# A change to a kernel

A Trainium2 kernel in Tile. Each change is traced through the code before it is run; then its result is given, and at the end why.

## The inputs

From the reference program:

~~~python
D_MODEL = 1024
BATCH = 1
SEQ = 512
DEPTH = 2
N_MIXERS = 4
HEAD_DIM = 64
N_HEADS_GROUP = D_MODEL // (N_MIXERS * HEAD_DIM)
GROUP_WIDTH = N_HEADS_GROUP * HEAD_DIM
MIX_WIDTH = N_MIXERS * GROUP_WIDTH
Q_BLK = 128
GRID_W = 64
NA_ROWS = 8
NA_COLS = 16
DIFF_QK_DIM = HEAD_DIM // 2
DIL_PATTERNS = ((128, 1), (512, 4), (2048, 16))
MLA_Q_RANK = D_MODEL // 4
MLA_KV_RANK = D_MODEL // 8
MLA_NOPE = HEAD_DIM
MLA_ROPE = HEAD_DIM // 2
MLA_V = HEAD_DIM
ROPE_THETA = 10000.0
T5_BUCKETS = 32
T5_MAX_DIST = 1024
T5_HEADS = 2 * N_HEADS_GROUP
D_FF = ((8 * D_MODEL + 3 * 256 - 1) // (3 * 256)) * 256
IN_WIDTH = 9 * GROUP_WIDTH + MLA_Q_RANK + MLA_KV_RANK + MLA_ROPE
EPS = 1e-6
kernel_name = 'hybrid_parallel_heads_encoder'
_drawn_inputs = setup_inputs
def setup_inputs(seed: int = 0) -> dict:
    key = jax.random.key(seed)
    ks = jax.random.split(key, 17)
    H = N_HEADS_GROUP
    def nrm(k, shape, scale):
        return jax.random.normal(k, shape, jnp.float32) * scale
    return {
        'x': nrm(ks[0], (BATCH, SEQ, D_MODEL), 1.0),
        'attn_norm': 1.0 + nrm(ks[1], (DEPTH, D_MODEL), 0.05),
        'w_in': nrm(ks[2], (DEPTH, D_MODEL, IN_WIDTH), D_MODEL ** -0.5),
        'na_rpb': nrm(ks[3], (DEPTH, H, 2 * NA_ROWS - 1, 2 * NA_COLS - 1), 0.1),
        'diff_lambda': nrm(ks[4], (DEPTH, 4, DIFF_QK_DIM), 0.1),
        'diff_subln': 1.0 + nrm(ks[5], (DEPTH, HEAD_DIM), 0.05),
        'mla_q_norm': 1.0 + nrm(ks[6], (DEPTH, MLA_Q_RANK), 0.05),
        'w_uq': nrm(ks[7], (DEPTH, MLA_Q_RANK, H * (MLA_NOPE + MLA_ROPE)), MLA_Q_RANK ** -0.5),
        'mla_kv_norm': 1.0 + nrm(ks[8], (DEPTH, MLA_KV_RANK), 0.05),
        'w_ukv': nrm(ks[9], (DEPTH, MLA_KV_RANK, H * (MLA_NOPE + MLA_V)), MLA_KV_RANK ** -0.5),
        't5_table': nrm(ks[10], (T5_BUCKETS, T5_HEADS), 0.1),
        'w_o': nrm(ks[11], (DEPTH, MIX_WIDTH, D_MODEL), MIX_WIDTH ** -0.5),
        'ffn_norm': 1.0 + nrm(ks[12], (DEPTH, D_MODEL), 0.05),
        'w_gate': nrm(ks[13], (DEPTH, D_MODEL, D_FF), D_MODEL ** -0.5),
        'w_up': nrm(ks[14], (DEPTH, D_MODEL, D_FF), D_MODEL ** -0.5),
        'w_down': nrm(ks[15], (DEPTH, D_FF, D_MODEL), D_FF ** -0.5),
        'final_norm': 1.0 + nrm(ks[16], (D_MODEL,), 0.05),
    }
def setup_inputs(seed=0):
    import zlib
    import numpy as np
    out = dict(_drawn_inputs(seed))
    spreads = {}
    factors = {'na_rpb': 5.962, 'mla_q_norm': 8.0, 'mla_kv_norm': 8.0}
    for name, (base, spread) in spreads.items():
        noise = np.random.default_rng([zlib.crc32(name.encode()), seed]).standard_normal(out[name].shape)
        drawn = base * np.exp(spread * noise) if base else spread * noise
        out[name] = __import__('jax').numpy.asarray(drawn.astype(out[name].dtype))
    for name, factor in factors.items():
        out[name] = (out[name] * factor).astype(out[name].dtype)
    return out
~~~

## The kernel

This version passes the check below. Parts that the changes do not touch are left out, as marked.

~~~python
import math
from contextlib import ExitStack
import numpy as np
import concourse.bass as bass
import concourse.tile as tile
from concourse import mybir
from concourse.masks import make_identity
from concourse._compat import with_exitstack
F32 = mybir.dt.float32
F32R = mybir.dt.float32r
AF = mybir.ActivationFunctionType
ALU = mybir.AluOpType
AX = mybir.AxisListType
PSUM = bass.MemoryType.PSUM
P = 128
D = 1024
S = 512
NL = 2
KD = D // P
DFF = 2816
KF = DFF // P
EPS = 1e-6
# ... lines 23 to 36 stand in the diff
    cst = pool("cst")
    wts = pool("wts")
# ... lines 39 to 47 stand in the diff
        made = {}
        def at(k):
            if k // 2 not in made:
                made[k // 2] = wide(f"x{nm}{k // 2}")
            return made[k // 2][:, k % 2, :]
        return at
    x = res_tiles("in")
    for k in range(KD):
        nc.sync.dma_start(x(k), xT[:, k, :])
    gn = cst.tile([P, G_N], F32, name="gn")
    nc.sync.dma_start(gn, gains)
    ident = cst.tile([P, P], F32, name="ident")
    make_identity(nc, ident)
    ones = cst.tile([P, P], F32, name="ones")
    nc.vector.memset(ones, 1.0)
    mhalf = cst.tile([P, 8], F32, name="mhalf")
    nc.vector.memset(mhalf, -0.5)
    hblk = cst.tile([P, 2], F32, name="hblk")
# ... lines 66 to 68 left out
    def slab(src, n, lo_eng, nm):
        raw = wts.tile([P, SLAB], F32, tag="raw", name=f"raw_{nm}", bufs=3)
        nc.sync.dma_start(raw[:, :n], src)
        hi = wts.tile([P, SLAB], F32R, tag="whi", name=f"whi_{nm}", bufs=2)
        lo = wts.tile([P, SLAB], F32R, tag="wlo", name=f"wlo_{nm}", bufs=2)
        nc.scalar.copy(hi[:, :n], raw[:, :n])
        step = 512 if lo_eng is nc.gpsimd else SLAB
        for c in range(0, n, step):
            c = slice(c, min(n, c + step))
            lo_eng.tensor_tensor(lo[:, c], raw[:, c], hi[:, c].bitcast(F32), op=ALU.subtract)
        return hi, lo
    def split(hi, lo, src, hi_eng=None):
        nc.scalar.copy(hi, src)
        nc.vector.tensor_tensor(lo, src, hi.bitcast(F32), op=ALU.subtract)
    def dense(pt, w, xs, wcol, first=True, last=True, n=None):
        whi, wlo = w
        nk = len(xs)
        for k in range(nk):
            nc.tensor.matmul(pt, whi[:, k, wcol], xs[k][:, 0, :], start=first and k == 0, stop=False)
            nc.tensor.matmul(pt, whi[:, k, wcol], xs[k][:, 1, :], start=False, stop=False)
        for k in range(nk):
            nc.tensor.matmul(pt, wlo[:, k, wcol], xs[k][:, 0, :], start=False, stop=last and k == nk - 1)
    def norm_inputs(x, gcol, nm):
        hs = []
        acc = cst.tile([P, S], F32, tag="ssq", name=f"ssq_{nm}", bufs=1)
# ... lines 94 to 100 left out
        for k in range(KD):
            if k == 0:
                nc.scalar.activation(acc, x(k), AF.Square)
            else:
                sq = cst.tile([P, S], F32, tag="sq", name=f"sq_{nm}{k}", bufs=2)
# ... lines 106 to 108 left out
    def inv_rms(sums, n, nm):
        pt = stat_bank(f"ms_{nm}")
        for c in range(4):
            for i, t in enumerate(sums):
                nc.tensor.matmul(pt[:, c : c + 1], t[:, c * P : (c + 1) * P], ones[:, :1],
                                 start=i == 0, stop=i == len(sums) - 1)
        col = cst.tile([P, 4], F32, tag="col", name=f"col_{nm}", bufs=4)
        nc.vector.tensor_scalar(col, pt[:, :4], 1.0 / n, EPS, op0=ALU.mult, op1=ALU.add)
        r = cst.tile([P, 4], F32, tag="rcol", name=f"rcol_{nm}", bufs=4)
        nc.gpsimd.tensor_tensor(r, col, mhalf[:, :4], op=ALU.pow)
        dg = cst.tile([P, 4, P], F32, tag="sq", name=f"dg_{nm}", bufs=2)
        nc.vector.tensor_tensor(dg, ident.unsqueeze(1).to_broadcast([P, 4, P]),
                                r.unsqueeze(2).to_broadcast([P, 4, P]), op=ALU.mult)
        pb = stat_bank(f"bc_{nm}")
        nc.tensor.matmul(pb, ones, dg.rearrange("p a b -> p (a b)"), start=True, stop=True)
        bc = cst.tile([P, S], F32, tag="bc", name=f"bc_{nm}", bufs=3)
        nc.scalar.copy(bc, pb)
        return r, bc
# ... lines 127 to 129 left out
        t = wts.tile([P, SLAB], F32, tag="raw", name=f"raw_sel{i}", bufs=3)
# ... lines 131 to 134 left out
    def spread(pt, s, order, src):
        step, off = ((128, 64), (160, 32))[order]
        w = selr[order]
        nc.tensor.matmul(pt, w[:, step * s + off : step * s + off + P], src[:, 0, :], start=True, stop=False)
        nc.tensor.matmul(pt, w[:, step * s : step * s + P], src[:, 1, :], start=False, stop=True)
# ... lines 140 to 145 left out
    oh = wts.tile([32, SLAB], F32, tag="raw", name="oh", bufs=3)
    nc.sync.dma_start(oh, onehot)
    cr = wts.tile([8, SLAB], F32, tag="raw", name="cr", bufs=3)
# ... lines 149 to 152 left out
        pt = acc_bank(f"t5_{i}")
        c = slice(i * 512, (i + 1) * 512)
        nc.tensor.matmul(pt[:8], tab, oh[:, c], start=True, stop=True)
        tbs = cst.tile([8, 512], F32, tag="sq", name=f"tbs{i}", bufs=2)
# ... lines 157 to 161 left out
    for l in range(NL):
        init = 0.8 - 0.6 * math.exp(-0.3 * l)
        sm = cst.tile([P, 2], F32, name=f"lsum{l}")
# ... lines 165 to 174 left out
    def attention(l, xsrc, x, hs, ssq, pl):
        r_col, r_bc = inv_rms([ssq], D, f"at{l}")
        wi = lambda i: w_in[l, i]
        k8 = lambda w, c: tuple(t.rearrange("p (k c) -> p k c", c=c) for t in w)
        ALL = slice(0, P)
        def st_tile(nm):
            return pl.tile([P, 2, S], F32R, tag="st", name=f"{nm}_{l}", bufs=NST)
        def in_tile(i, nm):
            w = k8(slab(wi(i), SLAB, nc.gpsimd, f"{nm}{l}"), P)
            pt = acc_bank(f"ip_{nm}{l}")
            dense(pt, w, hs, ALL)
            return pt
        def tmp(nm):
            return pl.tile([P, S], F32, tag="qf", name=f"{nm}_{l}", bufs=4)
        def pair_q(qf, nm):
            q = st_tile(f"qs_{nm}")
            nc.scalar.copy(q[0:64, 0, :], qf[0:64])
            nc.scalar.copy(q[64:128, 1, :], qf[64:128])
            nc.vector.tensor_tensor(q[64:128, 0, :], qf[0:64], q[0:64, 0, :].bitcast(F32), op=ALU.subtract)
            nc.vector.tensor_tensor(q[0:64, 1, :], qf[64:128], q[64:128, 1, :].bitcast(F32), op=ALU.subtract)
            return q
        def pair_k(kf, nm):
            ks = []
            for h in range(2):
                k = st_tile(f"ks_{nm}{h}")
                a, b = slice(64 * h, 64 * h + 64), slice(64 - 64 * h, 128 - 64 * h)
                nc.scalar.copy(k[a, 0, :], kf[a])
                nc.scalar.copy(k[b, 0, :], kf[a])
                nc.vector.tensor_tensor(k[a, 1, :], kf[a], k[a, 0, :].bitcast(F32), op=ALU.subtract)
                nc.gpsimd.tensor_tensor(k[b, 1, :], kf[a], k[a, 0, :].bitcast(F32), op=ALU.subtract)
                ks.append(k)
            return ks
        def scaled(pt, sc, bc, nm):
            t = tmp(nm)
            nc.vector.scalar_tensor_tensor(t, pt, sc, bc, op0=ALU.mult, op1=ALU.mult)
            return t
        def v_tokens(lhs, rhs, nk, col, nm):
            vh = pl.tile([P, 4, 256], F32R, tag="v", name=f"vh_{nm}{l}", bufs=4)
            vl = pl.tile([P, 4, 256], F32R, tag="v", name=f"vl_{nm}{l}", bufs=4)
# ... lines 214 to 228 left out
        def in_values(i, nm):
            wa = k8(slab(wi(i), SLAB, nc.gpsimd, f"v{nm}a{l}"), 256)
            wb = k8(slab(wi(i + 1), SLAB, nc.gpsimd, f"v{nm}b{l}"), 256)
            rhs = lambda k: tuple(t[:, k % 4, :] for t in (wa if k < 4 else wb))
            return v_tokens(hs, rhs, KD, r_col, nm)
        mix = {}
        def mix_tile(m, p):
            mix[m, p] = pl.tile([P, 2, S], F32R, tag="mix", name=f"mix{m}{p}_{l}", bufs=4)
            return mix[m, p]
        def soft(sc, bias, n, nm):
# ... lines 239 to 241 left out
            if bias is None:
                nc.vector.tensor_reduce(mx, sc, axis=AX.X, op=ALU.min)
                src = sc
            else:
                src = e[:, :n]
                nc.vector.tensor_tensor_reduce(out=src, in0=sc, in1=bias, scale=1.0, scalar=BIG,
                                               op0=ALU.add, op1=ALU.min, accum_out=mx)
            nc.scalar.activation(e[:, :n], src, AF.Exp, bias=mx, scale=-1.0, accum_out=den)
# ... lines 250 to 252 left out
        def score_bank(nm):
            return ps.tile([P, 512], F32, tag="sc", name=f"sc_{nm}", bufs=2)
        def transposed(e, dst, lo, pos):
            tp = ps.tile([P, 512], F32, tag="tp", name="tp", bufs=2)
            for j in range(4):
                nc.tensor.transpose(tp[:, j * P : (j + 1) * P], e[:, j * P : (j + 1) * P], ident)
            tv = tp.rearrange("p (j q) -> p j q", j=4)
            nc.scalar.copy(dst[:, :, pos], tv)
            nc.vector.tensor_tensor(lo[:, :, pos], tv, dst[:, :, pos].bitcast(F32), op=ALU.subtract)
        def attend(unit, v, m, p, fin):
            vh, vl = v
            for hh in range(2):
                nm = f"{m}{p}{hh}{l}"
                pv = ps.tile([P, 512], F32, tag="pv", name=f"pv_{nm}", bufs=1)
                for qp in range(2):
                    th = pl.tile([P, 4, 256], F32R, tag="PT", name=f"th_{nm}{qp}", bufs=4)
                    tl = pl.tile([P, 4, 256], F32R, tag="PT", name=f"tl_{nm}{qp}", bufs=4)
                    for qq in range(2):
                        e = unit(hh, 2 * qp + qq, f"{nm}{qp}{qq}")
                        transposed(e, th, tl, slice(qq * P, (qq + 1) * P))
                    o = pv[:, qp * 256 : (qp + 1) * 256]
                    vs = slice(p * P, (p + 1) * P)
                    for j in range(4):
# ... lines 276 to 282 stand in the diff
                r = slice(64 * hh, 64 * hh + 64)
                split(mt[r, 0, :], mt[r, 1, :], pv[r])
            return fin
        def rope_tile(nm):
# ... lines 287 to 314 stand in the diff
            nc.vector.tensor_tensor(ka[:32], ka[:32], r_bc[:32], op=ALU.mult)
            kr = pl.tile([P, S], F32R, tag="kr", name=f"krs_{l}", bufs=1)
            nc.scalar.copy(kr[0:32], ka[0:32])
# ... lines 318 to 394 stand in the diff
            def unit(hh, qb, nm):
                if hh not in tt:
                    tt[hh] = t5_tile(4 + 2 * p + hh)
                sc = score_bank(nm)
                t = slice(qb * P, (qb + 1) * P)
                nc.tensor.matmul(sc, q[:, hh, t], k[hh][:, 0, :], start=True, stop=False)
                nc.tensor.matmul(sc, q[:, hh, t], k[hh][:, 1, :], start=False, stop=True)
# ... lines 402 to 430 stand in the diff
                    tt[hh] = t5_tile(2 * p + hh)
                t = slice(qb * P, (qb + 1) * P)
# ... lines 433 to 439 stand in the diff
                nc.vector.tensor_scalar(e1, e1, r1, nlam[l], op0=ALU.mult, op1=ALU.mult)
                nc.vector.scalar_tensor_tensor(e0, e0, r0, e1, op0=ALU.mult, op1=ALU.add)
                return e0
# ... lines 443 to 449 stand in the diff
            for c in range(4):
                nc.tensor.matmul(pt[:, 2 * c : 2 * c + 2], sq[:, c * P : (c + 1) * P], hblk, start=True, stop=True)
            col = pl.tile([P, 8], F32, tag="bcol", name=f"obc{p}_{l}", bufs=2)
            nc.vector.tensor_scalar(col, pt[:, :8], 1.0 / 64, EPS, op0=ALU.mult, op1=ALU.add)
            rc = pl.tile([P, 8], F32, tag="bcol", name=f"obr{p}_{l}", bufs=2)
            nc.gpsimd.tensor_tensor(rc, col, mhalf, op=ALU.pow)
            rs = cst.tile([P, 8, 64], F32, tag="sq", name=f"obw{p}_{l}", bufs=2)
            nc.vector.tensor_copy(rs, rc.unsqueeze(2).to_broadcast([P, 8, 64]))
            pb = stat_bank(f"obb{p}{l}")
# ... lines 459 to 462 left out
            nc.vector.scalar_tensor_tensor(of, of, subg[:, l : l + 1], pb, op0=ALU.mult, op1=ALU.mult)
            mt = mix_tile(1, p)
            split(mt[:, 0, :], mt[:, 1, :], of)
# ... lines 466 to 473 left out
        def a_bias():
            raw = wts.tile([P, 4, 144], F32, tag="raw", name=f"nar_{l}", bufs=3)
            a = na_in[l]
            for h in range(4):
                nc.sync.dma_start(raw[:, h, :], bass.AP(tensor=a.tensor, offset=a.offset + 272 * h,
                                                        ap=[[1, P], [1, 144]]))
            bi = pl.tile([P, 4, 2, P], F32, tag="st", name=f"nabi_{l}", bufs=NST)
            for s in range(2):
                nc.vector.tensor_tensor(bi[:, :, s, :], nmask[:, s, :].unsqueeze(1).to_broadcast([P, 4, P]),
                                        raw[:, :, 143 - 16 * s : 15 - 16 * s if s == 0 else None : -1], op=ALU.subtract)
            rw = wts.tile([P, 4, 8, 24], F32, tag="raw", name=f"naw_{l}", bufs=3)
            a = na_ed[l]
            for r in range(8):
                nc.sync.dma_start(
                    rw[16 * r : 16 * r + 16].rearrange("p h a b -> p h (a b)"),
                    bass.AP(tensor=a.tensor, offset=a.offset + 24 * (7 - r), ap=[[4 * 368, 16], [368, 4], [1, 192]]))
            be = pl.tile([P, 4, 2, P], F32, tag="st", name=f"nabe_{l}", bufs=NST)
            for s in range(2):
# ... lines 492 to 521 stand in the diff
            bi, be = bias
            mt = mix_tile(0, p)
            place = [(0, 0), (3, 0), (0, 1), (1, 0), (1, 1), (2, 0), (2, 1), (3, 1)]
            for hh in range(2):
                nm = f"0{p}{hh}{l}"
                kk = k[hh].rearrange("p t (r j i) -> p t j r i", r=8, j=4)
                ee = []
                for b2 in range(2):
                    sc = score_bank(f"{nm}{b2}")
                    e2 = pl.tile([P, S], F32, tag="E", name=f"e_{nm}{b2}", bufs=4)
                    for bb in range(2):
                        b = 2 * b2 + bb
                        c = slice(bb * 256, (bb + 1) * 256)
                        jj = slice(b, b + 2) if b < 3 else slice(0, 4, 3)
                        lhs = q[:, hh, b * P : (b + 1) * P]
                        nc.tensor.matmul(sc[:, c], lhs, kk[:, 0, jj], start=True, stop=False)
                        nc.tensor.matmul(sc[:, c], lhs, kk[:, 1, jj], start=False, stop=True)
# ... lines 539 to 541 left out
                        bt = (bi if b < 3 else be)[:, 2 * p + hh].rearrange("p s k -> p (s k)")
                        nc.vector.tensor_tensor_reduce(out=e2[:, c], in0=sc[:, c], in1=bt, scale=1.0, scalar=BIG,
                                                       op0=ALU.add, op1=ALU.min, accum_out=mx)
                        nc.scalar.activation(e2[:, c], e2[:, c], AF.Exp, bias=mx, scale=-1.0, accum_out=den)
                        nc.vector.reciprocal(rd, den)
                        nc.vector.tensor_scalar(e2[:, c], e2[:, c], rd, None, op0=ALU.mult)
                    ee.append(e2)
                th = pl.tile([P, 8, P], F32R, tag="PT", name=f"th_{nm}", bufs=4)
                tl = pl.tile([P, 8, P], F32R, tag="PT", name=f"tl_{nm}", bufs=4)
                for g in range(2):
                    tp = ps.tile([P, 512], F32, tag="tp", name=f"tp_{nm}{g}", bufs=2)
                    for u in range(4):
                        b, s = place[4 * g + u]
                        c0 = (b % 2) * 256 + s * P
                        nc.tensor.transpose(tp[:, u * P : (u + 1) * P], ee[b // 2][:, c0 : c0 + P], ident)
                    split(th[:, 4 * g : 4 * g + 4, :].rearrange("p a b -> p (a b)"),
                          tl[:, 4 * g : 4 * g + 4, :].rearrange("p a b -> p (a b)"), tp)
                pv = ps.tile([P, 512], F32, tag="pv", name=f"pv_{nm}", bufs=1)
                pvb = pv.rearrange("p (b q) -> p b q", b=4)
                vs = slice(p * P, (p + 1) * P)
                outs = {0: slice(0, 4, 3), 1: slice(0, 2), 2: slice(1, 3), 3: slice(2, 4)}
                for n, j in enumerate((0, 2, 1, 3)):
                    o = pvb[:, outs[j], :]
                    ms = ((vh, th), (vh, tl), (vl, th))
                    for i, (vv, pp) in enumerate(ms):
                        nc.tensor.matmul(o, vv[:, j, vs], pp[:, 2 * j : 2 * j + 2, :],
                                         start=n == 0 and i == 0, stop=n == 3 and i == 2,
                                         skip_group_check=True)
# ... lines 570 to 611 stand in the diff
        for m in range(KF):
            pts = []
            for j in range(2):
                w = slab(w_gu[l, m, j], SLAB, nc.vector, f"gu{m}{j}{l}")
                w = tuple(t.rearrange("p (k c) -> p k c", c=P) for t in w)
                pt = acc_bank(f"gu{m}{j}{l}")
                dense(pt, w, hs, slice(0, P))
                pts.append(pt)
            t = lambda n: pl.tile([P, S], F32, tag=n, name=f"{n}{m}_{l}", bufs=2)
            g, u, th = t("g"), t("u"), t("th")
            nc.vector.tensor_tensor(g, pts[0], r_bc, op=ALU.mult)
            nc.scalar.activation(th, g, AF.Tanh, scale=0.5)
            nc.vector.scalar_tensor_tensor(u, pts[1], 0.5, r_bc, op0=ALU.mult, op1=ALU.mult)
            nc.vector.scalar_tensor_tensor(th, th, 1.0, g, op0=ALU.add, op1=ALU.mult)
            nc.gpsimd.tensor_tensor(u, u, th, op=ALU.mult)
            a = pl.tile([P, 2, S], F32R, tag="act", name=f"act{m}_{l}", bufs=KF)
            split(a[:, 0, :], a[:, 1, :], u)
            act.append(a)
        for m in range(KD):
            pt = acc_bank(f"dn{m}{l}")
            for i, k0 in enumerate(range(0, KF, 8)):
                n = min(8, KF - k0)
                w = slab(w_dn[l, m][:, k0 * P : (k0 + n) * P], n * P, nc.vector, f"dn{m}{i}{l}")
                w = tuple(t.rearrange("p (k c) -> p k c", c=P) for t in w)
                dense(pt, w, act[k0 : k0 + n], slice(0, P), first=k0 == 0, last=k0 + n == KF)
            nc.vector.tensor_tensor(x(m), x(m), pt, op=ALU.add)
            if l + 1 < NL:
                nc.sync.dma_start(xd[:, m, :], x(m))
    subg = cst.tile([P, NL], F32, name="subg")
    for l in range(NL):
        nc.vector.tensor_scalar(subg[:, l : l + 1], gn[:, G_SUB + l : G_SUB + l + 1],
                                1.0 - (0.8 - 0.6 * math.exp(-0.3 * l)), None, op0=ALU.mult)
    for l in range(NL):
# ... lines 645 to 647 left out
        with tc.tile_pool(name=f"att{l}", bufs=1) as pl:
            attention(l, xd if l else xT, x, hs, ssq, pl)
        hs, ssq = norm_inputs(x, G_FFN + KD * l, f"f{l}")
        with tc.tile_pool(name=f"ffn{l}", bufs=1) as pl:
            ffn(l, x, hs, ssq, pl)
    acc = cst.tile([P, S], F32, tag="ssq", name="ssq_fin", bufs=1)
    for k in range(KD):
        if k == 0:
            nc.scalar.activation(acc, x(k), AF.Square)
        else:
            sq = cst.tile([P, S], F32, tag="sq", name=f"sq_fin{k}", bufs=2)
            nc.scalar.activation(sq, x(k), AF.Square)
            nc.vector.tensor_tensor(acc, acc, sq, op=ALU.add)
    _, bc = inv_rms([acc], D, "fin")
# ... lines 662 to 671 left out
def _layout(i):
# ... lines 673 to 675 left out
    o["xT"] = a["x"][0].T.reshape(KD, P, S).transpose(1, 0, 2)
    cols = lambda v: v.reshape(-1, P).T
    o["gains"] = np.concatenate(
        [cols(a["attn_norm"]), cols(a["ffn_norm"]), cols(a["final_norm"]), cols(a["mla_q_norm"]),
         cols(a["mla_kv_norm"]), np.concatenate([a["diff_subln"].T] * 2, 0)], 1)
    o["lamv"] = a["diff_lambda"].reshape(NL, 4, 32)
    wi, kr = [], []
    half = np.concatenate([np.arange(16, 32), np.arange(16)])
    for l in range(NL):
        w = a["w_in"][l]
        g = lambda j, n=256: w[:, 256 * j : 256 * j + n]
        sl = [_tiles(g(9), P), _tiles(w[:, 2560:2688], P)]
        for q, k, v in ((6, 7, 8), (3, 4, 5)):
            vv = g(v)
            sl.append(np.stack([_tiles(vv[s : s + 512], 256)[0] for s in (0, 512)]))
            tq, tk = _tiles(g(q), P), _tiles(g(k), P)
            sl.append(np.stack([tq[0], tk[0], tq[1], tk[1]]))
        sl.append(_tiles(g(2), P))
        tq, tk = _tiles(g(0), P), _tiles(g(1), P)
        sl.append(np.stack([tq[0], tk[0], tq[1], tk[1]]))
        wi.append(np.concatenate(sl, 0))
        r = w[:, 2688:2720]
        kr.append(_tiles(np.concatenate([r, r[:, half]], 1), 64)[0])
    o["w_in"] = np.stack(wi)
    o["w_kr"] = np.stack(kr)
    uq, ukv, wo, gu, dn = [], [], [], [], []
    for l in range(NL):
        w = a["w_uq"][l].reshape(256, 4, 96)
        w = np.concatenate([w[:, :, :64].reshape(256, 256), w[:, :, 64:].reshape(256, 128),
                            w[:, :, 64:][:, :, half].reshape(256, 128)], 1)
# ... lines 706 to 716 stand in the diff
    o["na_in"] = np.concatenate([np.zeros((NL, 4, 16), f), rp[..., 7:23].reshape(NL, 4, 240),
                                 np.zeros((NL, 4, 16), f)], 2)[..., ::-1]
    z = np.zeros((NL, 4, 15, 1), f)
    sides = [np.concatenate([rp[..., 8:31], z], 3).reshape(NL, 4, 360),
             np.concatenate([rp[..., 0:23], z], 3).reshape(NL, 4, 360)]
    ed = []
    for t in sides:
        for c in range(8):
            n = 7 - c
            ed.append(np.concatenate([t[..., n:], np.zeros((NL, 4, n + 8), f)], 2))
    o["na_ed"] = np.stack(ed, 1)
    d = 511 - np.arange(SLAB)
    oh = np.zeros((32, SLAB), f)
    oh[_bucket(d), np.arange(SLAB)] = 1.0
# ... lines 731 to 734 left out
    o["crow"] = np.concatenate([np.zeros((4, SLAB), f), np.tile(row, (4, 1))], 0)
    inv = np.power(f(10000.0), -np.arange(16, dtype=f) / f(16))
    ang = np.arange(S, dtype=f)[:, None] * inv[None, :]
    cos, sin = np.cos(ang).T.astype(f), np.sin(ang).T.astype(f)
    o["rope"] = np.stack([np.tile(np.concatenate([cos, cos], 0), (4, 1)),
# ... lines 740 to 744 left out
            s[32 * q + m, c + m] = 1.0
    o["sel"] = s
    i1 = np.arange(P) % 16
    mk = np.zeros((P, 2, P), f)
    mk[:, 0] = np.where(i1[None, :] >= i1[:, None], 0, BIG)
    mk[:, 1] = np.where(i1[None, :] < i1[:, None], 0, BIG)
    o["na_mask"] = mk
# ... lines 752 to 758 stand in the diff
    from concourse.bass_utils import run_bass_kernel_spmd as _run
    nc = _bacc.Bacc("TRN2", target_bir_lowering=False, num_devices=1)
    data = _layout(inputs)
    arrays, args = {}, []
    for name in _INS:
        a = data[name]
# ... lines 765 to 771 stand in the diff
    return np.ascontiguousarray(got.transpose(1, 0, 2).reshape(D, S).T)[None]
~~~

## The check

Each version is built for the chip and then run in the instruction-level simulator with its race detector on. The run must end, and the outputs must be finite and agree with the reference within bounds. A version can fail by a data race, a semaphore race, a deadlock, NaN or inf, wrong values, a read of memory that it has not written, or a refusal by the build. The simulator fills memory that was never written with NaN and refuses most reads of bytes that still belong to an earlier tile. Tile gives a tile its slot at its first write; tiles of one tag take their slots in the order in which the code first writes them, while other ready work may be reordered; a deadlock over slots is found when the kernel is built.

## Change 1, to the kernel above

~~~diff
--- before.py
+++ after.py
@@ -23,14 +23,14 @@
 BIG = 3.0e38
 SLAB = 1024
 SEL0, SEL1 = 576, 640
+TCKW = dict(schedule_with_timeline_sim=True)
 NST = 9
-TCKW = dict(schedule_with_timeline_sim=True)
 G_ATT, G_FFN, G_FIN, G_MQ, G_MKV, G_SUB = 0, 16, 32, 40, 44, 46
 G_N = 48
 IN_D, IN_C, IN_B, IN_A = 0, 3, 9, 15
 N_IN = 21
 @with_exitstack
-def tile_encoder(ctx, tc, xT, gains, lamv, w_in, w_kr, w_uq, w_ukv, w_o, w_gu, w_dn,
+def tile_encoder(ctx, tc, xT, gains, lamv, w_in, w_kr, w_uq, w_ukv, w_o0, w_o1, w_o2, w_gu, w_dn,
                  t5, na_in, na_ed, onehot, crow, rope, sel, na_mask, na_emask, out):
     nc = tc.nc
     pool = lambda name, **k: ctx.enter_context(tc.tile_pool(name=name, bufs=1, **k))
@@ -39,9 +39,9 @@
     ps = pool("ps", space=PSUM)
     drm = pool("drm", space=bass.MemoryType.DRAM)
     def acc_bank(nm):
-        return ps.tile([P, 512], F32, tag="acc", name=nm, bufs=3)
+        return ps.tile([P, 512], F32, tag="acc", name=nm, bufs=2)
     def stat_bank(nm):
-        return ps.tile([P, 512], F32, tag="tp", name=nm, bufs=2)
+        return ps.tile([P, 512], F32, tag="sm", name=nm, bufs=1)
     def wide(nm, dt=F32):
         return cst.tile([P, 2, S], dt, tag="h", name=nm, bufs=12)
     def res_tiles(nm):
@@ -276,7 +276,9 @@
                         nc.tensor.matmul(o, vh[:, j, vs], th[:, j, :], start=j == 0, stop=False)
                         nc.tensor.matmul(o, vh[:, j, vs], tl[:, j, :], start=False, stop=False)
                         nc.tensor.matmul(o, vl[:, j, vs], th[:, j, :], start=False, stop=j == 3)
-                fin(hh, pv)
+                    if qp == 1:
+                        fin(hh, pv)
+                    yield
         def plain_fin(m, p):
             mt = mix_tile(m, p)
             def fin(hh, pv):
@@ -287,28 +289,28 @@
             t = wts.tile([P, 2, S], F32, tag="raw", name=f"rope{nm}_{l}", bufs=3)
             nc.sync.dma_start(t, rope)
             return t
-        def d_inputs():
-            sums, cqs = [], []
-            for i in range(2):
-                pt = in_tile(IN_D + i, f"cq{i}")
-                cqf = pl.tile([P, S], F32, tag="qf", name=f"cq{i}_{l}", bufs=4)
-                nc.vector.tensor_tensor(cqf, pt, r_bc, op=ALU.mult)
-                sq = cst.tile([P, S], F32, tag="sq", name=f"cqs{i}_{l}", bufs=2)
-                nc.scalar.activation(sq, cqf, AF.Square)
-                sums.append(sq)
-                cqs.append(cqf)
-            pt = in_tile(IN_D + 2, "ckv")
-            ckf = pl.tile([P, S], F32, tag="qf", name=f"ckv_{l}", bufs=4)
-            nc.vector.tensor_tensor(ckf, pt, r_bc, op=ALU.mult)
-            sq = cst.tile([P, S], F32, tag="sq", name=f"cks_{l}", bufs=2)
-            nc.scalar.activation(sq, ckf, AF.Square)
-            _, fq = inv_rms(sums, 256, f"q{l}")
+        def d_latent(i, nm):
+            pt = in_tile(IN_D + i, nm)
+            f = tmp(nm)
+            nc.vector.tensor_tensor(f, pt, r_bc, op=ALU.mult)
+            return f
+        def d_square(f, nm):
+            sq = cst.tile([P, S], F32, tag="sq", name=f"{nm}_{l}", bufs=2)
+            nc.scalar.activation(sq, f, AF.Square)
+            return sq
+        def d_normed(s, g0, nm):
+            t = wide(f"cn_{nm}_{l}", F32R)
+            g = gn[:, g0 : g0 + 1]
+            nc.scalar.activation(t[:, 0, :], s, AF.Copy, scale=g)
+            nc.vector.scalar_tensor_tensor(t[:, 1, :], s, g, t[:, 0, :].bitcast(F32),
+                                           op0=ALU.mult, op1=ALU.subtract)
+            return t
+        def d_rope_key():
             ropeT = rope_tile("k")
             w = k8(slab(w_kr[l], 512, nc.gpsimd, f"kr{l}"), 64)
             pt = acc_bank(f"kr{l}")
             dense(pt[:64], w, hs, slice(0, 64))
-            ka = tmp("kra")
-            kb = tmp("krb")
+            ka, kb = tmp("kra"), tmp("krb")
             nc.vector.tensor_tensor(ka[:32], pt[0:32], ropeT[0:32, 0, :], op=ALU.mult)
             nc.vector.tensor_tensor(kb[:32], pt[32:64], ropeT[32:64, 1, :], op=ALU.mult)
             nc.vector.tensor_tensor(ka[:32], ka[:32], kb[:32], op=ALU.add)
@@ -318,77 +320,64 @@
             nc.scalar.copy(kr[64:96], ka[0:32])
             nc.vector.tensor_tensor(kr[32:64], ka[0:32], kr[0:32].bitcast(F32), op=ALU.subtract)
             nc.vector.tensor_tensor(kr[96:128], ka[0:32], kr[0:32].bitcast(F32), op=ALU.subtract)
-            fkc, fk = inv_rms([sq], 128, f"kv{l}")
-            def normed(srcs, g0, nm):
-                o = []
-                for i, s in enumerate(srcs):
-                    t = wide(f"cn_{nm}{i}_{l}", F32R)
-                    g = gn[:, g0 + i : g0 + i + 1]
-                    nc.scalar.activation(t[:, 0, :], s, AF.Copy, scale=g)
-                    nc.vector.scalar_tensor_tensor(t[:, 1, :], s, g, t[:, 0, :].bitcast(F32),
-                                                   op0=ALU.mult, op1=ALU.subtract)
-                    o.append(t)
-                return o
-            cn = normed(cqs, G_MQ + 2 * l, "q")
-            kn = normed([ckf], G_MKV + l, "k")
-            return cn, kn, fq, fk, fkc, kr
-        def d_project(dn):
+            return kr
+        def d_weights():
+            wq = k8(slab(w_uq[l], SLAB, nc.gpsimd, f"uq{l}"), 512)
+            wk = k8(slab(w_ukv[l], 512, nc.gpsimd, f"ukv{l}"), 512)
+            return wq, wk
+        def d_pair(p, dn, ws):
             cn, kn, fq, fk, fkc, kr = dn
-            sc = -(96.0 ** -0.5)
-            wq = k8(slab(w_uq[l], SLAB, nc.gpsimd, f"uq{l}"), 512)
-            qs, kss = [], []
-            wk = k8(slab(w_ukv[l], 512, nc.gpsimd, f"ukv{l}"), 512)
-            for p in range(2):
-                pt = acc_bank(f"uq{p}{l}")
-                dense(pt, wq, cn, slice(p * P, (p + 1) * P))
-                qs.append(pair_q(scaled(pt, sc, fq, f"qn{p}"), f"d{p}"))
-                pt = acc_bank(f"uk{p}{l}")
-                dense(pt, wk, kn, slice(p * P, (p + 1) * P))
-                kss.append(pair_k(scaled(pt, 1.0, fk, f"kn{p}"), f"d{p}"))
+            wq, wk = ws
+            pt = acc_bank(f"uq{p}{l}")
+            dense(pt, wq, cn, slice(p * P, (p + 1) * P))
+            q = pair_q(scaled(pt, -(96.0 ** -0.5), fq, f"qn{p}"), f"d{p}")
+            pt = acc_bank(f"uk{p}{l}")
+            dense(pt, wk, kn, slice(p * P, (p + 1) * P))
+            return q, pair_k(scaled(pt, 1.0, fk, f"kn{p}"), f"d{p}")
+        def d_rest(dn, ws):
+            cn, kn, fq, fk, fkc, kr = dn
+            wq, wk = ws
             v = v_tokens(kn, lambda k: tuple(t[:, 0, 256:512] for t in wk), 1, fkc, "d")
             ropeT = rope_tile("q")
-            ra = pl.tile([P, S], F32, tag="qf", name=f"ra_{l}", bufs=4)
-            rb = pl.tile([P, S], F32, tag="qf", name=f"rb_{l}", bufs=4)
+            ra, rb = tmp("ra"), tmp("rb")
             for i, t in enumerate((ra, rb)):
                 pt = acc_bank(f"ur{i}{l}")
                 dense(pt, wq, cn, slice((2 + i) * P, (3 + i) * P))
-                nc.vector.scalar_tensor_tensor(t, pt, sc, ropeT[:, i, :], op0=ALU.mult, op1=ALU.mult)
+                nc.vector.scalar_tensor_tensor(t, pt, -(96.0 ** -0.5), ropeT[:, i, :], op0=ALU.mult, op1=ALU.mult)
             nc.vector.tensor_tensor(ra, ra, rb, op=ALU.add)
             nc.vector.tensor_tensor(ra, ra, fq, op=ALU.mult)
-            rn = pl.tile([P, 2, S], F32R, tag="st", name=f"rn_{l}", bufs=NST)
+            rn = st_tile("rn")
             split(rn[:, 0, :], rn[:, 1, :], ra)
             qr = []
             for hp in range(2):
-                t = pl.tile([P, 2, S], F32R, tag="st", name=f"qr{hp}_{l}", bufs=NST)
+                t = st_tile(f"qr{hp}")
                 for hh in range(2):
-                    h = 2 * hp + hh
-                    pt = acc_bank(f"qr{h}{l}")
-                    spread(pt, h, 0, rn)
+                    pt = stat_bank(f"qr{hp}{hh}{l}")
+                    spread(pt, 2 * hp + hh, 0, rn)
                     nc.scalar.copy(t[:, hh, :], pt)
                 qr.append(t)
-            return qs, kss, qr, kr, v
-        def d_attend(p, prj):
-            qs, kss, qr, kr, v = prj
+            return qr, v
+        def d_attend(p, qk, rest, kr):
+            (q, ks), (qr, v) = qk, rest
             def unit(hh, qb, nm):
                 sc = score_bank(nm)
                 t = slice(qb * P, (qb + 1) * P)
-                nc.tensor.matmul(sc, qs[p][:, hh, t], kss[p][hh][:, 0, :], start=True, stop=False)
-                nc.tensor.matmul(sc, qs[p][:, hh, t], kss[p][hh][:, 1, :], start=False, stop=False)
+                nc.tensor.matmul(sc, q[:, hh, t], ks[hh][:, 0, :], start=True, stop=False)
+                nc.tensor.matmul(sc, q[:, hh, t], ks[hh][:, 1, :], start=False, stop=False)
                 nc.tensor.matmul(sc, qr[p][:, hh, t], kr, start=False, stop=True)
                 e, rd = soft(sc, None, S, nm)
                 nc.vector.tensor_scalar(e, e, rd, None, op0=ALU.mult)
                 return e
-            attend(unit, v, 3, p, plain_fin(3, p))
+            yield from attend(unit, v, 3, p, plain_fin(3, p))
         def t5_tile(h):
             t = pl.tile([P, 896], F32, tag="aux", name=f"t5_{h}_{l}", bufs=2)
             a = tb[h : h + 1, :]
             nc.sync.dma_start(t, bass.AP(tensor=a.tensor, offset=a.offset, ap=[[1, P], [1, 896]]))
             return t
-        def c_project(p):
-            i = IN_C + 2 + 2 * p
-            q = pair_q(scaled(in_tile(i, f"qc{p}"), -0.125, r_bc, f"qc{p}"), f"c{p}")
-            k = pair_k(scaled(in_tile(i + 1, f"kc{p}"), 1.0, r_bc, f"kc{p}"), f"c{p}")
-            return q, k
+        def c_query(p):
+            return pair_q(scaled(in_tile(IN_C + 2 + 2 * p, f"qc{p}"), -0.125, r_bc, f"qc{p}"), f"c{p}")
+        def c_key(p):
+            return pair_k(scaled(in_tile(IN_C + 3 + 2 * p, f"kc{p}"), 1.0, r_bc, f"kc{p}"), f"c{p}")
         def c_attend(p, prj, v):
             q, k = prj
             tt = {}
@@ -402,29 +391,28 @@
                 e, rd = soft(sc, tt[hh][:, 511 + P * qb : P * qb - 1 if qb else None : -1], S, nm)
                 nc.vector.tensor_scalar(e, e, rd, None, op0=ALU.mult)
                 return e
-            attend(unit, v, 2, p, plain_fin(2, p))
-        def b_project(p):
-            i = IN_B + 2 + 2 * p
-            nat = []
-            for j, (sc, nm) in enumerate(((-(32.0 ** -0.5), "qb"), (1.0, "kb"))):
-                f = scaled(in_tile(i + j, f"{nm}{p}"), sc, r_bc, f"{nm}{p}")
-                t = pl.tile([P, 2, S], F32R, tag="st", name=f"{nm}n{p}_{l}", bufs=NST)
-                split(t[:, 0, :], t[:, 1, :], f)
-                nat.append(t)
-            st = []
-            for s in range(4):
-                t = st_tile(f"sb{p}{s}")
-                for j in range(2):
-                    pt = acc_bank(f"sb{p}{s}{j}{l}")
-                    spread(pt, s, j, nat[j])
-                    if j == 0:
-                        nc.scalar.copy(t[:, j, :], pt)
-                    else:
-                        nc.vector.tensor_copy(t[:, j, :], pt)
-                st.append(t)
-            return st
-        def b_attend(p, st, v):
-            tt = {}
+            yield from attend(unit, v, 2, p, plain_fin(2, p))
+        def b_natural(p, j):
+            sc, nm = ((-(32.0 ** -0.5), "qb"), (1.0, "kb"))[j]
+            f = scaled(in_tile(IN_B + 2 + 2 * p + j, f"{nm}{p}"), sc, r_bc, f"{nm}{p}")
+            t = pl.tile([P, 2, S], F32R, tag="st", name=f"{nm}n{p}_{l}", bufs=NST)
+            split(t[:, 0, :], t[:, 1, :], f)
+            return t
+        def b_attend(p, nat, v):
+            tt, st = {}, {}
+            def stacks(hh):
+                st[hh] = []
+                for c in range(2):
+                    t = st_tile(f"sb{p}{hh}{c}")
+                    for j in range(2):
+                        pt = stat_bank(f"sb{p}{hh}{c}{j}{l}")
+                        spread(pt, 2 * hh + c, j, nat[j])
+                        if j == 0:
+                            nc.scalar.copy(t[:, j, :], pt)
+                        else:
+                            nc.vector.tensor_copy(t[:, j, :], pt)
+                    st[hh].append(t)
+            stacks(0)
             of = pl.tile([P, S], F32, tag="qf", name=f"ob{p}_{l}", bufs=4)
             def unit(hh, qb, nm):
                 if hh not in tt:
@@ -433,7 +421,7 @@
                 es = []
                 for c in range(2):
                     sc = score_bank(f"{nm}{c}")
-                    s = st[2 * hh + c]
+                    s = st[hh][c]
                     nc.tensor.matmul(sc, s[:, 0, t], s[:, 1, :], start=True, stop=True)
                     es.append(soft(sc, tt[hh][:, 511 + P * qb : P * qb - 1 if qb else None : -1], S, f"{nm}{c}"))
                 (e0, r0), (e1, r1) = es
@@ -443,7 +431,10 @@
             def fin(hh, pv):
                 r = slice(64 * hh, 64 * hh + 64)
                 nc.scalar.copy(of[r], pv[r])
-            attend(unit, v, 1, p, fin)
+            for g in attend(unit, v, 1, p, fin):
+                if 1 not in st:
+                    stacks(1)
+                yield
             sq = cst.tile([P, S], F32, tag="sq", name=f"obs{p}_{l}", bufs=2)
             nc.scalar.activation(sq, of, AF.Square)
             pt = stat_bank(f"obm{p}{l}")
@@ -492,30 +483,31 @@
                 nc.gpsimd.tensor_scalar(be[:, :, s, :].rearrange("p h (a b) -> p h a b", a=8), rw[:, :, :, 0:16],
                                         -1.0, emask[:, s : s + 1], op0=ALU.mult, op1=ALU.add)
             return bi, be
-        def a_project(p):
-            i = IN_A + 2 + 2 * p
-            pt = in_tile(i, f"qa{p}")
+        def a_query(p):
+            pt = in_tile(IN_A + 2 + 2 * p, f"qa{p}")
             f = tmp(f"qa{p}")
             nc.vector.tensor_tensor(q3(f), blk3(pt), blk3(r_bc), op=ALU.mult)
             nc.vector.tensor_tensor(qe(f), edge(pt), edge(r_bc), op=ALU.mult)
-            q = pair_q(f, f"a{p}")
-            k = pair_k(scaled(in_tile(i + 1, f"ka{p}"), -0.125, r_bc, f"ka{p}"), f"a{p}")
-            return q, k
-        def a_values():
-            vh = pl.tile([P, 4, 256], F32R, tag="v", name=f"vh_a{l}", bufs=4)
-            vl = pl.tile([P, 4, 256], F32R, tag="v", name=f"vl_a{l}", bufs=4)
-            for p in range(2):
+            return pair_q(f, f"a{p}")
+        def a_key(p):
+            return pair_k(scaled(in_tile(IN_A + 3 + 2 * p, f"ka{p}"), -0.125, r_bc, f"ka{p}"), f"a{p}")
+        va = []
+        def a_values(p):
+            if not va:
+                va.append(pl.tile([P, 4, 256], F32R, tag="v", name=f"vh_a{l}", bufs=4))
+                va.append(pl.tile([P, 4, 256], F32R, tag="v", name=f"vl_a{l}", bufs=4))
+            vh, vl = va
+            if True:
                 pt = in_tile(IN_A + p, f"va{p}")
                 f = tmp(f"va{p}")
                 cols = lambda t: t.rearrange("p (r j i) -> p j r i", r=8, j=4)
                 nc.vector.tensor_tensor(f.rearrange("p (j r i) -> p j r i", j=4, r=8), cols(pt), cols(r_bc),
                                         op=ALU.mult)
-                tp = acc_bank(f"vat{p}{l}")
+                tp = stat_bank(f"vat{p}{l}")
                 for j in range(4):
                     nc.tensor.transpose(tp[:, j * P : (j + 1) * P], f[:, j * P : (j + 1) * P], ident)
                 c = slice(p * P, (p + 1) * P)
                 split(vh[:, :, c], vl[:, :, c], tp.rearrange("p (j d) -> p j d", j=4))
-            return vh, vl
         def a_attend(p, prj, v, bias):
             q, k = prj
             vh, vl = v
@@ -570,42 +562,75 @@
                 r = slice(64 * hh, 64 * hh + 64)
                 for f, g in ((blk3, q3), (edge, qe)):
                     split(f(mt[r, 0, :]), f(mt[r, 1, :]), g(pv[r]))
-        def out_part(part, kts, last):
-            for mp in range(4):
-                w = slab(w_o[l, part, mp], SLAB, nc.gpsimd, f"wo{part}{mp}{l}")
-                w = tuple(t.rearrange("p (m k c) -> p m k c", m=2, k=4) for t in w)
-                for mm in range(2):
-                    m = 2 * mp + mm
-                    pt = acc_bank(f"wo{part}{m}{l}")
-                    dense(pt, (w[0][:, mm], w[1][:, mm]), kts, ALL)
-                    if part == 0:
-                        xi = cst.tile([P, S], F32, tag="sq", name=f"xi{m}_{l}", bufs=2)
-                        nc.sync.dma_start(xi, xsrc[:, m, :])
-                        nc.vector.tensor_tensor(x(m), xi, pt, op=ALU.add)
-                    else:
-                        nc.vector.tensor_tensor(x(m), x(m), pt, op=ALU.add)
-        vb = in_values(IN_B, "b")
-        pb0 = b_project(0)
-        b_attend(0, pb0, vb)
-        pb1 = b_project(1)
-        dn = d_inputs()
-        b_attend(1, pb1, vb)
-        pd = d_project(dn)
-        vc = in_values(IN_C, "c")
-        pc0 = c_project(0)
-        d_attend(0, pd)
-        pc1 = c_project(1)
-        d_attend(1, pd)
-        va = a_values()
-        pa0 = a_project(0)
-        c_attend(0, pc0, vc)
-        ab = a_bias()
-        pa1 = a_project(1)
-        c_attend(1, pc1, vc)
-        out_part(0, [mix[1, 0], mix[1, 1], mix[3, 0], mix[3, 1]], False)
-        a_attend(0, pa0, va, ab)
-        a_attend(1, pa1, va, ab)
-        out_part(1, [mix[2, 0], mix[2, 1], mix[0, 0], mix[0, 1]], True)
+                yield
+        def out_tiles(part, ms, kts, first):
+            nk = len(kts)
+            w = slab((w_o0, w_o1, w_o2)[part][l][:, ms[0] * nk * P : (ms[-1] + 1) * nk * P], SLAB, nc.gpsimd, f"wo{part}{ms[0]}{l}")
+            w = tuple(t.rearrange("p (m k c) -> p m k c", m=len(ms), k=nk) for t in w)
+            for i, m in enumerate(ms):
+                pt = acc_bank(f"wo{part}{m}{l}")
+                dense(pt, (w[0][:, i], w[1][:, i]), kts, ALL)
+                if first:
+                    xi = cst.tile([P, S], F32, tag="sq", name=f"xi{m}_{l}", bufs=2)
+                    nc.sync.dma_start(xi, xsrc[:, m, :])
+                    nc.vector.tensor_tensor(x(m), xi, pt, op=ALU.add)
+                else:
+                    nc.vector.tensor_tensor(x(m), x(m), pt, op=ALU.add)
+        g = {}
+        def put(name, fn):
+            def piece():
+                g[name] = fn()
+            return piece
+        def run(steps, pieces):
+            pieces = list(pieces)
+            for i, _ in enumerate(steps):
+                if i < len(pieces):
+                    for f in pieces[i]:
+                        f()
+        mixes = lambda m: [mix[m, 0], mix[m, 1]]
+        out4 = lambda part, m0, ms, first: (lambda: out_tiles(part, list(range(m0, m0 + 4)), mixes(ms), first))
+        g["vb"] = in_values(IN_B, "b")
+        nb = [[b_natural(0, 0), b_natural(0, 1)], []]
+        def q_stats():
+            g["fq"] = inv_rms([g["sq0"], g["sq1"]], 256, f"q{l}")[1]
+            g["cn"] = [d_normed(g[f"cq{i}"], G_MQ + 2 * l + i, f"q{i}") for i in range(2)]
+        def kv_stats():
+            g["fkc"], g["fk"] = inv_rms([g["sqk"]], 128, f"kv{l}")
+            g["kn"] = [d_normed(g["ckv"], G_MKV + l, "k")]
+        def dn():
+            return g["cn"], g["kn"], g["fq"], g["fk"], g["fkc"], g["kr"]
+        run(b_attend(0, nb[0], g["vb"]), [
+            [lambda: nb[1].append(b_natural(1, 0))],
+            [lambda: nb[1].append(b_natural(1, 1))],
+            [put("cq0", lambda: d_latent(0, "cq0")), put("sq0", lambda: d_square(g["cq0"], "sq0"))],
+            [put("cq1", lambda: d_latent(1, "cq1")), put("sq1", lambda: d_square(g["cq1"], "sq1")), q_stats],
+        ])
+        run(b_attend(1, nb[1], g["vb"]), [
+            [put("ckv", lambda: d_latent(2, "ckv")), put("sqk", lambda: d_square(g["ckv"], "sqk")), kv_stats],
+            [put("kr", d_rope_key)],
+            [put("wd", d_weights), put("d0", lambda: d_pair(0, dn(), g["wd"]))],
+            [put("d1", lambda: d_pair(1, dn(), g["wd"])), put("dr", lambda: d_rest(dn(), g["wd"]))],
+        ])
+        run(d_attend(0, g["d0"], g["dr"], g["kr"]), [
+            [], [put("vc", lambda: in_values(IN_C, "c"))], [put("cq", lambda: c_query(0))], [put("ck", lambda: c_key(0))],
+        ])
+        run(d_attend(1, g["d1"], g["dr"], g["kr"]), [
+            [out4(0, 0, 1, True)], [out4(0, 4, 1, True)], [], [],
+        ])
+        run(c_attend(0, (g["cq"], g["ck"]), g["vc"]), [
+            [put("cq", lambda: c_query(1))], [put("ck", lambda: c_key(1))], [lambda: a_values(0)], [lambda: a_values(1)],
+        ])
+        run(c_attend(1, (g["cq"], g["ck"]), g["vc"]), [
+            [put("aq", lambda: a_query(0))], [put("ak", lambda: a_key(0))], [put("ab", a_bias)], [],
+        ])
+        run(a_attend(0, (g["aq"], g["ak"]), va, g["ab"]), [
+            [put("aq", lambda: a_query(1)), put("ak", lambda: a_key(1))], [out4(1, 0, 3, False)],
+        ])
+        run(a_attend(1, (g["aq"], g["ak"]), va, g["ab"]), [
+            [out4(1, 4, 3, False)], [],
+        ])
+        for m in range(0, 8, 2):
+            out_tiles(2, [m, m + 1], mixes(2) + mixes(0), False)
     def ffn(l, x, hs, ssq, pl):
         _, r_bc = inv_rms([ssq], D, f"ff{l}")
         act = []
@@ -706,11 +731,13 @@
         uq.append(_tiles(w, 512)[0])
         w = a["w_ukv"][l].reshape(128, 4, 128)
         ukv.append(np.concatenate([w[:, :, :64].reshape(128, 256), w[:, :, 64:].reshape(128, 256)], 1))
-        w = a["w_o"][l].reshape(8, P, 4, 2, P)
-        wo.append(np.stack([w[[2, 3, 6, 7]], w[[4, 5, 0, 1]]]).transpose(0, 3, 2, 4, 1, 5).reshape(2, 4, P, SLAB))
+        w = a["w_o"][l].reshape(8, P, 8, P)
+        wo.append([w[k].transpose(1, 2, 0, 3).reshape(P, -1) for k in ([2, 3], [6, 7], [4, 5, 0, 1])])
         gu.append(np.stack([_tiles(a["w_gate"][l], P), _tiles(a["w_up"][l], P)], 1))
         dn.append(_tiles(a["w_down"][l], P))
-    o["w_uq"], o["w_ukv"], o["w_o"] = np.stack(uq), np.stack(ukv), np.stack(wo)
+    o["w_uq"], o["w_ukv"] = np.stack(uq), np.stack(ukv)
+    for j in range(3):
+        o[f"w_o{j}"] = np.stack([w[j] for w in wo])
     o["w_gu"], o["w_dn"] = np.stack(gu), np.stack(dn)
     o["t5"] = a["t5_table"]
     rp = a["na_rpb"]
@@ -752,7 +779,7 @@
     side = (np.arange(P) // 8) % 2
     o["na_emask"] = np.stack([np.where(side == 0, 0, BIG), np.where(side == 1, 0, BIG)], 1).astype(f)
     return {n: np.ascontiguousarray(v) for n, v in o.items()}
-_INS = ["xT", "gains", "lamv", "w_in", "w_kr", "w_uq", "w_ukv", "w_o", "w_gu", "w_dn", "t5", "na_in", "na_ed",
+_INS = ["xT", "gains", "lamv", "w_in", "w_kr", "w_uq", "w_ukv", "w_o0", "w_o1", "w_o2", "w_gu", "w_dn", "t5", "na_in", "na_ed",
         "onehot", "crow", "rope", "sel", "na_mask", "na_emask"]
 def kernel(**inputs):
     import concourse.bacc as _bacc
@@ -765,7 +792,7 @@
         arrays[f"in_{name}_dram"] = a
         args.append(nc.dram_tensor(f"in_{name}_dram", a.shape, mybir.dt.from_np(a.dtype), kind="ExternalInput").ap())
     args.append(nc.dram_tensor("out_0_dram", (P, KD, S), F32, kind="ExternalOutput").ap())
-    with tile.TileContext(nc) as tc:
+    with tile.TileContext(nc, **TCKW) as tc:
         tile_encoder(tc, *args)
     r = _run(nc, [arrays], core_ids=[0])
     got = r.results[0]["out_0_dram"]
~~~

### Trace

1. The diff, in order.
 - `TCKW` moves, and at the end is passed to `tile.TileContext`.
 - Signature and `_INS`: `w_o` becomes `w_o0, w_o1, w_o2`.
 - PSUM: `acc` 3 to 2 banks; `stat_bank` moves from tag `tp` to `sm`, 1 bank.
 - `attend` becomes a generator: `fin` under `if qp == 1`, `yield` per qp.
 - Mixer D splits into `d_latent`, `d_square`, `d_normed`, `d_rope_key`, `d_weights`, `d_pair`, `d_rest` (tags `qf`, `sq`, `h`, `st`, `v`, `sm` among others).
 - C and A projections split; B's stacks are made per head through `sm`; `a_values(p)` fills a shared list `va`.
 - `out_part` becomes `out_tiles`; `run` interleaves pieces with attention steps.
 - Host: `w_o` is laid out in three arrays.

2. PSUM. Tags: `acc` 2, `sm` 1, `sc` 2, `tp` 2, `pv` 1, which is 8 banks of 2 KiB, equal to the eight banks the Trainium skill's PSUM page gives. Is one `sm` slot enough? In `inv_rms`, `pt` is last read by the `col` tensor_scalar, and `pb` is first written by a matmul that depends on it. `b_attend`'s tail does the same with `obm` and `obb`. Stacks, `qr` and `vat` each evacuate before the next. Is `acc` 2 enough? `ffn` holds `pts[0]` and `pts[1]`, both read before the next m; all other printed users hold one. The body of `v_tokens` is left out.

3. `pv` across a yield. Bank `pv` is half filled when pieces run. Qp 0 writes columns 0 to 255 with `start=j == 0`; qp 1 starts columns 256 to 511, clearing bits, not data, and the first half no longer accumulates. Pieces touch `acc` and `sm`, never `pv`. `fin` reads after both halves. Four yields for B, C and D; A yields inside `for hh`, so two. The piece lists have 4, 4, 4, 4, 4, 4, 2, 2 entries, and none is skipped.

4. Names before use. `nb[1]` receives both tiles at steps 1 and 2 of `b_attend(0)`. `sq0` and `cq0` come at step 3, `q_stats` at step 4. `kv_stats`, `kr`, `wd`, `d0`, then `d1` and `dr` run in `b_attend(1)`, before `d_attend(0, g["d0"], ...)`. `dn()` is called inside lambdas after all six keys exist. `g["cq"]` is rebound during `c_attend(0)`, but the tuple was built before. `mixes` is evaluated when the piece runs: mix 1 exists at `d_attend(1)`, mix 3 at `a_attend(0)`. `stacks(1)` runs at the first yield, and heads 1 read `st[1]` only at the third unit group. `for g in attend(...)` is local to `b_attend`.

5. Tag `st`, 9 slots, in first-write order: natural 2, stacks 2, stacks 2, natural(1) 2, which is 8. `b_attend(1)` adds 2: the first natural pair died in `stacks(1)`. Two more reuse the other natural tile and a finished stack. `d_pair(0)` takes 3 from old stacks, `d_pair(1)` takes 3 after the second natural pair and head-0 stacks die. `rn`, `qr0`, `qr1` come after the fourth yield, when all stacks are read. Live in `d_attend(0)`: 6 + 2 = 8, and `c_query(0)` makes 9. `c_key(0)` follows the last unit, when three tiles of pair 0 are dead. Late: aq0, ak0 pair, bi, be, aq1, ak1 pair is 8. It closes at 9.

6. Tags `qf`, `sq`, `bc`, `v`, `kr`. `of` gets its slot at `fin(0)`; with cq0 and cq1 live that is 3 of 4. In `b_attend(1)`, `of`, `ra`, `rb` is 3. `sq`: sq0 and sq1 hold both slots between steps 3 and 4; `dg` needs one only after the sums matmuls read them, and units use no `sq`. `bc`: r_bc, fq, fk is 3 of 3. `v`: vb and d's is 4; vc needs vb dead, true after `b_attend(1)`; va needs d's dead, true after `d_attend(1)`.

7. Weights. `whi`/`wlo` have 2 slots; `d_weights` holds both from step 3 to step 4 of `b_attend(1)`. Does any slab fall between? `d_pair` and `d_rest` take only a `raw` rope tile, and the head in between takes none. Closed.

8. Tag `h`, 12 slots. hs takes 8, cn and kn 3, and the x rewritten by `out_tiles` 4 more. First x write is at `d_attend(1)` step 1; cn and kn were last read in `d_rest`, so 8 + 4 = 12 fits while hs is still live. The line that gives attention fresh x tiles is left out; the old code equally wrote x beside cn through `xi`, and the input comes from `xsrc`.

9. Tag `mix`, 4 slots. Mix 1 and mix 3 fill four; part 0 (mix 1) is consumed in `d_attend(1)` before mix 2's first write. Mix[0,0] is first written in `a_attend(0)` head 0 while mix 3 and mix 2 hold all four, and mix 3's last reader is `out4(1, 4, 3, False)`, later in the code. Is that a cycle? Those readers need mix 3, x from part 0, `raw`/`whi`/`wlo` and `acc` slots. Users ahead on those tags are aq(1), ak(1) and `out4(1, 0, ...)`; they need `st`, `qf` and `acc`, with st slots from C, none from mix[0,0]. The blocked work, `pv` of head 1 and then PT, is not in the readers' inputs. Other ready work may be reordered, so the readers run and free two slots for mix[0,0] and mix[0,1]. No cycle.

10. Output weights. `w[k]` is (nk,P,8,P), transposed to (P,8,nk,P); column is m·nk·128 + k·128 + c. Part 0, m0=4: columns 1024 to 2047, `m=4, k=2`, 1024 wide. Part 2, m=6: 6·512=3072 to 4095, `m=2, k=4`. Row blocks [2,3], [6,7], [4,5,0,1] match mixes 1, 3, then 2+0. Only part 0 passes `first`, writing all eight x(m) once. Argument order matches `_INS`.

11. Values: d_normed gains `G_MQ + 2*l + i` and `G_MKV + l` are as before; scales −96^−0.5, −0.125 and −32^−0.5 stay with the same operands. New `sm` reads are by ScalarE and VectorE, legal on PSUM. No new SBUF tag appears.

12. Weighing. No fault is established. The riskiest access is mix[0,0]'s first write waiting on readers later in the code; it closes because `out4(1, 4, 3, False)` depends on nothing behind that write. Residual risk lies in the scheduler option now in force and in unseen `v_tokens` with two `acc` banks. A pass is forecast.

Verdict before the run: it passes the check (chance of passing: 80 in 100).

### Result

The version passed the check.

## Why change 1 passed

A near version deadlocked:

~~~text
DeadlockException: Deadlock detected!
Tile t5_4_0_2235 (needed by I-2236, InstDMACopy from kernel.py::375) is waiting for a slot of tag 'aux' of pool 'att0' (bufs=2); all of that tag's slots are held by t5_2_0_918, t5_3_0_1199.
Tile obs0_0_874 (needed by I-875, InstActivation from kernel.py::439) is waiting for a slot of tag 'sq' of pool 'cst' (bufs=2); all of that tag's slots are held by sq0_0_767, sq1_0_872.
Tile uk00_1294 (needed by I-1295, InstMatmult from kernel.py::87) is waiting for a slot of tag 'acc' of pool 'ps' (bufs=2); all of that tag's slots are held by kr0_1160, uq00_1280.
[cut]
~~~

From that version to this one:

~~~diff
--- before.py
+++ after.py
@@ -592,10 +592,4 @@
         g["vb"] = in_values(IN_B, "b")
         nb = [[b_natural(0, 0), b_natural(0, 1)], []]
-        run(b_attend(0, nb[0], g["vb"]), [
-            [lambda: nb[1].append(b_natural(1, 0))],
-            [lambda: nb[1].append(b_natural(1, 1))],
-            [put("cq0", lambda: d_latent(0, "cq0")), put("sq0", lambda: d_square(g["cq0"], "sq0"))],
-            [put("cq1", lambda: d_latent(1, "cq1")), put("sq1", lambda: d_square(g["cq1"], "sq1"))],
-        ])
         def q_stats():
             g["fq"] = inv_rms([g["sq0"], g["sq1"]], 256, f"q{l}")[1]
@@ -606,7 +600,13 @@
         def dn():
             return g["cn"], g["kn"], g["fq"], g["fk"], g["fkc"], g["kr"]
+        run(b_attend(0, nb[0], g["vb"]), [
+            [lambda: nb[1].append(b_natural(1, 0))],
+            [lambda: nb[1].append(b_natural(1, 1))],
+            [put("cq0", lambda: d_latent(0, "cq0")), put("sq0", lambda: d_square(g["cq0"], "sq0"))],
+            [put("cq1", lambda: d_latent(1, "cq1")), put("sq1", lambda: d_square(g["cq1"], "sq1")), q_stats],
+        ])
         run(b_attend(1, nb[1], g["vb"]), [
-            [q_stats, put("ckv", lambda: d_latent(2, "ckv")), put("sqk", lambda: d_square(g["ckv"], "sqk"))],
-            [kv_stats, put("kr", d_rope_key)],
+            [put("ckv", lambda: d_latent(2, "ckv")), put("sqk", lambda: d_square(g["ckv"], "sqk")), kv_stats],
+            [put("kr", d_rope_key)],
             [put("wd", d_weights), put("d0", lambda: d_pair(0, dn(), g["wd"]))],
             [put("d1", lambda: d_pair(1, dn(), g["wd"])), put("dr", lambda: d_rest(dn(), g["wd"]))],
~~~

The place most easily broken is tag `sq` (`bufs=2`) at the end of `b_attend(0, ...)`. Its fourth piece list writes `sq1` while `sq0` is live, so both slots are taken, and the generator's tail then writes `obs0` in the same tag. The line that keeps it right is `q_stats` at the end of that fourth list: the matmuls of `inv_rms([g["sq0"], g["sq1"]], ...)` stand ahead of the tail and read both tiles. `dg` needs only a slot that these reads free.

The near version had `q_stats` first in the lists of `b_attend(1, ...)`, after the tail. The message shows it: `obs0_0_874` waits for tag `sq`, held by `sq0_0_767` and `sq1_0_872`. Their readers write the `sm` bank of `inv_rms`. That tag has one slot, and `obm0`, whose matmuls read `obs0`, comes first on it. The `sm` link is likely, as the printed message does not name it. The `aux` and `acc` waits are likely consequences.

The rule comes from the check's text and the message: a tile gets its slot at its first write, and tiles of one tag are first written in code order.

`kv_stats` likewise moved beside `sqk`. This simulator pass settles nothing about the chip.

The trace in hindsight. The forecast was right, but the trace never tested the place that broke in the near version. Step 6 came nearest, closing `dg` against `sq0` and `sq1`, yet it left out `obs` and `obw` in the tail of `b_attend`. Step 6 is false in "sq0 and sq1 hold both slots between steps 3 and 4": `sq1` is written in the fourth list, so only `sq0` is held between.
Step 8 is false in "the old code equally wrote x beside cn": the old `out_part(0, ...)` follows `c_attend(1, pc1, vc)`, after `cn`'s last read in `d_project`.
Steps 2 and 8 rested on left-out lines. The pass settles the doubts about two `acc` banks, the scheduler option and `mix[0,0]`.

To carry over. When pieces are interleaved into a generator that has code after its last yield, list the tags its tail writes, and check that tiles of those tags made in the last pieces have their readers ahead of the tail.
